# A change to a kernel

A Trainium2 kernel in Tile. Each change is traced through the code before it is run; then its result is given, and at the end why.

## The inputs

From the reference program:

~~~python
D_MODEL = 1024
BATCH = 1
SEQ = 1024
DEPTH = 2
CHUNK = 64
Q_BLOCK = 128
NORM_EPS = 1e-6
MLA_HEADS = 4
MLA_Q_RANK = 256
MLA_KV_RANK = 128
MLA_NOPE = 128
MLA_ROPE = 64
MLA_V = 128
MLA_WIDTH = MLA_HEADS * MLA_V
ROPE_THETA = 10000.0
SSD_HEADS = 8
SSD_HEAD_DIM = 64
SSD_WIDTH = SSD_HEADS * SSD_HEAD_DIM
SSD_GROUPS = 2
SSD_STATE = 128
SSD_CONV = 4
SSD_XBC = SSD_WIDTH + 2 * SSD_GROUPS * SSD_STATE
RWKV_HEADS = 8
RWKV_HEAD_DIM = 64
RWKV_WIDTH = RWKV_HEADS * RWKV_HEAD_DIM
DECAY_LORA = 64
ICLR_LORA = 64
DECAY_SCALE = 0.606531
GN_EPS = 64e-5
D_MIX = MLA_WIDTH + SSD_WIDTH + RWKV_WIDTH
IN_SPLIT_SIZES = (MLA_Q_RANK, MLA_KV_RANK, MLA_ROPE, MLA_WIDTH,
                  SSD_WIDTH, SSD_XBC, SSD_HEADS,
                  RWKV_WIDTH, RWKV_WIDTH, RWKV_WIDTH, DECAY_LORA, ICLR_LORA, RWKV_WIDTH)
D_IN = (MLA_Q_RANK + MLA_KV_RANK + MLA_ROPE + MLA_WIDTH + SSD_WIDTH + SSD_XBC + SSD_HEADS
        + 3 * RWKV_WIDTH + DECAY_LORA + ICLR_LORA + RWKV_WIDTH)
~~~

The reference program's inputs, by name, type and shape:

~~~text
x: float32 [1, 1024, 1024]
c: float32 [1, 1024]
positions: int32 [1, 1024]
ada_w: float32 [2, 1024, 3072]
ada_b: float32 [2, 3072]
norm_w: float32 [2, 1024]
w_in: float32 [2, 1024, 4680]
q_norm_w: float32 [2, 256]
w_uq: float32 [2, 256, 768]
kv_norm_w: float32 [2, 128]
w_ukv: float32 [2, 128, 1024]
conv_w: float32 [2, 4, 1024]
conv_b: float32 [2, 1024]
dt_bias: float32 [2, 8]
a_log: float32 [2, 8]
d_skip: float32 [2, 8]
ssd_norm_w: float32 [2, 512]
mu_rkv: float32 [2, 3, 512]
mu_w: float32 [2, 64]
mu_a: float32 [2, 64]
w0: float32 [2, 512]
w_lora_b: float32 [2, 64, 512]
a0: float32 [2, 512]
a_lora_b: float32 [2, 64, 512]
k_k: float32 [2, 512]
k_a: float32 [2, 512]
r_k: float32 [2, 8, 64]
lnx_w: float32 [2, 512]
lnx_b: float32 [2, 512]
w_out: float32 [2, 1536, 1024]
final_norm_w: float32 [1024]
~~~

## The kernel

This version passes the check below. Parts that the changes do not touch are left out, as marked.

~~~python
from contextlib import ExitStack
import concourse.bass as bass
import concourse.tile as tile
from concourse import bass_utils, mybir
from concourse._compat import with_exitstack
F32 = mybir.dt.float32
F32R = mybir.dt.float32r
I32 = mybir.dt.int32
AF = mybir.ActivationFunctionType
ALU = mybir.AluOpType
AX = mybir.AxisListType
L = 2
P = 128
KT = 8
HT = 512
NEG = -3.0e38
EPS = 1e-6
GN_EPS = 64e-5
DECAY = 0.606531
T_WA = 0
T_R, T_K, T_V, T_G = 1, 5, 9, 13
# ... lines 22 to 26 left out
T_GM = 33
N_TILES = 37
PP_NORM, PP_MUR, PP_MUK, PP_MUV, PP_MUWA = 0, 8, 12, 16, 20
# ... lines 30 to 32 left out
PP_QN, PP_KVN, PP_ADAB = 93, 95, 96
PP_DTB, PP_ALOG, PP_DSK, PP_FN = 120, 128, 136, 144
# ... lines 35 to 41 stand in the diff
    taps = taps or {}
    V, S, G, PE, SP = nc.vector, nc.scalar, nc.gpsimd, nc.tensor, nc.sync
    mark = taps.get("_mark", lambda x: None)
    if "_wrap" in taps:
        V, S, G, PE, SP = (taps["_wrap"](x) for x in (V, S, G, PE, SP))
    cpool = ctx.enter_context(tc.tile_pool(name="cpool", bufs=1))
    lpool = ctx.enter_context(tc.tile_pool(name="lpool", bufs=1))
    sm = ctx.enter_context(tc.tile_pool(name="sm", bufs=3))
    wp = ctx.enter_context(tc.tile_pool(name="wp", bufs=2))
    hp = ctx.enter_context(tc.tile_pool(name="hp", bufs=N_H2))
# ... lines 52 to 57 stand in the diff
    ctr = [0]
    def nm(s):
        ctr[0] += 1
        return f"{s}{ctr[0]}"
    def mk(pool, tag, dshape):
        def f(shape=dshape, dt=F32):
            return pool.tile(list(shape), dt, name=nm(tag), tag=tag)
        return f
    h2 = mk(hp, "h2", (P, HT))
# ... lines 67 to 79 stand in the diff
        return ap.bitcast(F32)
    def bc(ap, axis, n):
        u = ap.unsqueeze(axis)
# ... lines 83 to 85 left out
    def hs_(e):
        return slice(64 * e, 64 * e + 64)
# ... lines 88 to 94 left out
    ones = cst[:, C_ON:C_ON + 128]
# ... lines 96 to 103 left out
    S.activation(cth, craw, AF.Tanh, scale=0.5)
    V.scalar_tensor_tensor(cth, cth, 1.0, craw, op0=ALU.add, op1=ALU.mult)
    V.tensor_scalar(cact, cth, 0.5, None, op0=ALU.mult)
    rope_d = dr.tile([2, P, 1024], F32, name="rope_d", bufs=1)
    def make_rope():
# ... lines 109 to 114 left out
        kk = ru()
        V.tensor_scalar(kk, pos, 0.15915494309189535, 12582912.0, op0=ALU.mult, op1=ALU.add)
# ... lines 117 to 121 left out
        V.tensor_scalar(cc, pos, 1.5707963267948966, None, op0=ALU.add)
        V.tensor_scalar(kk, cc, 3.141592653589793, None, op0=ALU.is_gt)
        V.scalar_tensor_tensor(cc, kk, -6.283185307179586, cc, op0=ALU.mult, op1=ALU.add)
        for t in (pos, cc):
            V.tensor_scalar(t, t, pi, -pi, op0=ALU.min, op1=ALU.max)
            S.activation(t, t, AF.Sin)
# ... lines 128 to 160 stand in the diff
        SP.dma_start(pp, A["pp"][l])
        dp = lpool.tile([P, 96], F32, name=nm("dp"), tag="dp", bufs=2)
# ... lines 163 to 181 left out
        lora = lpool.tile([P, HT], F32, name=nm("lora"), tag="lora")
# ... lines 183 to 188 left out
        d["kc"] = dr.tile([4, 4, P, HT], F32, name=nm("kc"), tag="kc")
        d["kpc"] = dr.tile([2, P, HT], F32, name=nm("kpc"), tag="kpc")
        return d
    def ada(l, d):
        mark("ada")
        pp = d["pp"]
        md = lpool.tile([P, 24], F32, name=nm("md"), tag="md", bufs=2)
        for m in (1, 0, 2):
            acc = ru()
            for kt in range(KT):
                raw = wp.tile([P, 1024], F32, name=nm("wr"), tag="wr")
                SP.dma_start(raw, A["ada"][l, m, kt])
                if kt == 0:
# ... lines 202 to 208 stand in the diff
            V.tensor_tensor(o, pst[:, 0:8], pp[:, PP_ADAB + 8 * m:PP_ADAB + 8 * m + 8], op=ALU.add)
            if m == 1:
                V.scalar_tensor_tensor(o, o, 1.0, pp[:, PP_NORM:PP_NORM + 8], op0=ALU.add, op1=ALU.mult)
        d["B"], d["A"], d["gate"] = md[:, 0:8], md[:, 8:16], md[:, 16:24]
    def load_x(x_d, sl):
        xs = []
        for kt in range(KT):
            t = rt()
            SP.dma_start(t, x_d[:, kt, sl])
            xs.append(t)
# ... lines 219 to 229 stand in the diff
            t = xs[kt]
            V.tensor_tensor(t, t, pb, op=ALU.mult)
            V.tensor_scalar(t, t, d["A"][:, kt:kt + 1], d["B"][:, kt:kt + 1], op0=ALU.mult, op1=ALU.add)
# ... lines 233 to 237 left out
    def proj(pst, wh, wl, xh, xl, nk, w0=0, step=128):
        n = 3 * nk
        i = 0
        for kt in range(nk):
            ws = slice(w0 + kt * step, w0 + kt * step + 128)
# ... lines 243 to 252 stand in the diff
    def silu2(pst, dst, alloc):
        th = alloc()
        S.activation(th, pst, AF.Tanh, scale=0.5)
        V.scalar_tensor_tensor(dst, th, 1.0, pst, op0=ALU.add, op1=ALU.mult)
    def shifted(pst, d, muc, omc, hf, alloc):
        o = alloc()
        mu = d["pp"][:, muc:muc + 1]
        bnd = d["bnd"][:, omc:omc + 1]
        S.activation(o, pst, AF.Identity, scale=d["om"][:, omc:omc + 1])
        V.scalar_tensor_tensor(o[:, 1:HT], pst[:, 0:HT - 1], mu, o[:, 1:HT], op0=ALU.mult, op1=ALU.add)
        if hf == 0:
            V.tensor_scalar(bnd, pst[:, HT - 1:HT], mu, None, op0=ALU.mult)
        else:
# ... lines 266 to 289 stand in the diff
        G.tensor_scalar(lw, lw, -0.5 * DECAY, -0.5 * DECAY, op0=ALU.mult, op1=ALU.add)
        V.tensor_tensor_scan(lw, smask, lw, 0.0, op0=ALU.mult, op1=ALU.add)
        Pt = rt((P, 8, 65))
# ... lines 293 to 295 left out
        S.activation(iP, lw, AF.Exp, scale=-1.0)
        sq = lw
        S.activation(sq, k, AF.Square, scale=pp[:, PP_KK + p:PP_KK + p + 1])
# ... lines 299 to 301 left out
        V.tensor_tensor(m, m, k, op=ALU.mult)
        V.tensor_tensor(th, th, k, op=ALU.mult)
        bv = rk_()
        V.scalar_tensor_tensor(bv, r, pp[:, PP_RK + p:PP_RK + p + 1], m, op0=ALU.mult, op1=ALU.mult)
        BK = ru((P, 8, 2, 64))
        Ge = [ru((P, 8, 2, 64)) for _ in range(2)]
        for e in range(2):
            hs = hs_(e)
            V.tensor_tensor(BK[hs, :, e, :], c8(th)[hs], c8(iP)[hs], op=ALU.mult)
            G.tensor_tensor(BK[hs, :, 1 - e, :], c8(m)[hs], c8(iP)[hs], op=ALU.mult)
            V.scalar_tensor_tensor(Ge[e][hs, :, 0, :], c8(k)[hs], d["nkk"][hs, p:p + 1], Pt[hs, :, 0:64],
                                   op0=ALU.mult, op1=ALU.mult)
# ... lines 314 to 320 stand in the diff
        qd = dr.tile([4, 8, 32], F32, name=nm("qd"), tag="qd")
        for e in range(2):
# ... lines 323 to 329 stand in the diff
        Bm = rk_((P, 8, 64))
        for e in range(2):
# ... lines 332 to 338 stand in the diff
                       Ge[e][hs, 4 * g + c].rearrange("p a t -> p (a t)"))
                S.activation(Ar[hs, cs], pDv[hs, :, 0:64], AF.Copy)
                V.tensor_tensor(Bm[hs, cs], pDv[hs, :, 64:128], bc(minc[hs], 1, 4), op=ALU.mult)
                V.tensor_tensor(Ge[e][ks, cs].rearrange("p c a t -> p c (a t)"), pDv[ks],
# ... lines 343 to 355 stand in the diff
        for e in range(2):
# ... lines 357 to 368 stand in the diff
    def tinv(Ar, qd):
        mark("tinv")
        ad = dr.tile([4, 8, 32, 32], F32, name=nm("ad"), tag="ad")
# ... lines 372 to 384 left out
        iqs = s1(8, "iqs")
        iqm = s1(32, "iqm")
        V.tensor_tensor(iqm.rearrange("p (m s) -> p m s", s=4), iq.rearrange("p (m s) -> p m s", s=4),
# ... lines 388 to 402 stand in the diff
            SP.dma_start(td[:, :, s], TT[32 * s:32 * s + 32])
        T = rk_((P, 8, 64))
        G.memset(T, 0.0)
        tdv = td.rearrange("(a c) m s t -> a (m s) c t", c=8)
# ... lines 407 to 416 stand in the diff
        qb = [slice(64 * e + 32, 64 * e + 64) for e in range(2)]
# ... lines 418 to 422 left out
        for c in range(8):
            for e in range(2):
                mm(w2[qa[e], c], Ws[qb[e], c], T[qb[e], c, 32:64])
        for e in range(2):
            S.activation(T[qa[e], :, 32:64], w2[qa[e]], AF.Copy)
# ... lines 428 to 434 stand in the diff
            if hf == 0:
                V.memset(X[hs, 0, hs], 0.0)
            else:
                V.tensor_copy(X[hs, 0, hs], St[hs, p])
        Y = rk_((P, 8, 64))
# ... lines 440 to 448 stand in the diff
            Z = s1(64, "Z")
            S.activation(Z, pc[:, 0:64], AF.Copy)
# ... lines 451 to 461 stand in the diff
                if dst is not None:
                    V.scalar_tensor_tensor(dst, pc[hs, 128:192], PC[hs, c:c + 1], sp_[hs], op0=ALU.mult, op1=ALU.add)
# ... lines 464 to 470 stand in the diff
        mark("rtail")
        pp = d["pp"]
        mu = s1(8, "mu")
# ... lines 474 to 487 stand in the diff
        pTv = pT.rearrange("p (c t) -> p c t", c=4)
# ... lines 489 to 492 left out
        V.scalar_tensor_tensor(YT, YT, pp[:, PP_LNW + p:PP_LNW + p + 1], u["bv"], op0=ALU.mult, op1=ALU.add)
        V.scalar_tensor_tensor(YT, YT, pp[:, PP_LNB + p:PP_LNB + p + 1], u["sg"], op0=ALU.add, op1=ALU.mult)
        SP.dma_start(yd[2, p], YT)
    def ssd_dt(d, dtT):
# ... lines 497 to 503 stand in the diff
        xx, u, z, z2, q, dt, dA, ac = (sp[:, i] for i in range(8))
# ... lines 505 to 508 left out
        S.activation(u, u, AF.Exp, scale=-1.0)
        V.tensor_scalar(z, u, 2.0, None, op0=ALU.add)
        V.reciprocal(z, z)
        V.tensor_tensor(z, z, u, op=ALU.mult)
        V.tensor_tensor(z2, z, z, op=ALU.mult)
# ... lines 514 to 516 left out
        V.scalar_tensor_tensor(q, q, 1.0, z, op0=ALU.add, op1=ALU.mult)
# ... lines 518 to 524 stand in the diff
        ae = s1(2, "ae")
        V.tensor_copy(ae[0:32], aT[0:32, 63:128:64])
        accd = dr.tile([32, 128], F32, name=nm("accd"), tag="accd")
# ... lines 528 to 534 stand in the diff
        cd = sm.tile([P, 4, 8, 2], F32, name=nm("cd"), tag="cd", bufs=1)
# ... lines 536 to 538 left out
        y.update(dt=v4(dt), ac=v4(ac), e=v4(u), cd=cd, accd=accd)
        return y
    def conv(pst, d, fi, hf):
# ... lines 542 to 548 left out
        acc = b2()
        cw = [d["cvh"][:, 8 + 4 * fi + j:9 + 4 * fi + j] for j in range(4)]
        S.activation(acc, pst, AF.Identity, scale=cw[3], bias=d["cvh"][:, fi:fi + 1])
# ... lines 552 to 558 left out
    def ssd(l, d, H, hf, yd, kpe):
        pp = d["pp"]
        pst = inproj(l, T_KD, H)
        dtT = b2()
# ... lines 563 to 568 stand in the diff
        for g in range(2):
# ... lines 570 to 575 stand in the diff
            src = s["accd"].rearrange("(j h) t -> j h t", j=4)
            for par in range(2):
# ... lines 578 to 586 left out
                S.activation(ABs[i], ABs[i], AF.Exp)
# ... lines 588 to 594 stand in the diff
                h2s = slice(4 * g + 2 * i, 4 * g + 2 * i + 2)
                for q in range(2):
                    js = slice(2 * q, 2 * q + 2)
                    V.tensor_tensor(xdt[q][:, :, 2 * i:2 * i + 2], pv[:, js], bc(s["dt"][:, js, h2s], 3, 64), op=ALU.mult)
# ... lines 599 to 610 stand in the diff
                    cs = slice(128 * j + 64 * par, 128 * j + 64 * par + 64)
                    mm(pcv[hs_(par), j], u["B"][:, cs], u["C"][:, cs])
# ... lines 613 to 618 left out
            for j2 in range(2):
# ... lines 620 to 641 stand in the diff
                    for h in range(4):
                        for par in range(2):
                            rows = hs_(par)
# ... lines 645 to 652 left out
                else:
# ... lines 654 to 670 stand in the diff
            for g in range(2):
                V.scalar_tensor_tensor(t[:, 256 * g:256 * g + 256], pT[:, 256 * g:256 * g + 256], 0.5,
# ... lines 673 to 676 left out
        V.tensor_scalar(ss, ss, 1.0 / 512, EPS, op0=ALU.mult, op1=ALU.add)
        G.tensor_tensor(ss, ss, nhalf[:, 0:4], op=ALU.pow)
# ... lines 679 to 685 stand in the diff
            V.tensor_tensor(o.rearrange("p (f t) -> p f t", f=4), pT.rearrange("p (f t) -> p f t", f=4),
# ... lines 687 to 733 stand in the diff
            S.activation(sw[64 * b:64 * b + 32], src[64 * b + 32:64 * b + 64], AF.Copy)
            S.activation(sw[64 * b + 32:64 * b + 64], src[64 * b:64 * b + 32], AF.Copy)
# ... lines 736 to 809 stand in the diff
                Ps = [[], []]
                for a in range(2):
                    qb = 2 * qp + a
                    qs = slice(128 * qb, 128 * qb + 128)
                    n = 128 * (qb + 4 * hf + 1)
                    nb = (n + HT - 1) // HT
                    mx = s1(2, "mx")
# ... lines 817 to 830 stand in the diff
                        banks.append((pst, w))
                    sc = m["sq"][:, qb:qb + 1]
# ... lines 833 to 843 left out
                    rs = s1(1, "rsm")
# ... lines 845 to 853 stand in the diff
                            if last and kk == 1 and a == 0:
# ... lines 855 to 859 left out
                    ph, pl = b2(dt=F32R), b2(dt=F32R)
# ... lines 861 to 865 left out
                    for kk in range(2):
                        a0 = 128 if (last and kk == 1) else 0
# ... lines 868 to 908 stand in the diff
            xs = load_x(x_in, sl)
            if l > 0 and hf == 0:
                ada(l, d)
            H = make_h(d, xs, norm_stat(xs))
# ... lines 913 to 946 stand in the diff
    import numpy as np
# ... lines 948 to 973 left out
    rope = uq[..., 128:].reshape(2, 2, 128, 2, 128).transpose(0, 2, 3, 1, 4)
# ... lines 975 to 980 left out
    pp = [t(i["norm_w"])] + [t(i["mu_rkv"][:, j]) for j in range(3)]
# ... lines 982 to 1022 left out
~~~

## The check

Each version is built for the chip and then run in the instruction-level simulator with its race detector on. The run must end, and the outputs must be finite and agree with the reference within bounds. A version can fail by a data race, a semaphore race, a deadlock, NaN or inf, wrong values, a read of memory that it has not written, or a refusal by the build. The simulator fills memory that was never written with NaN and refuses most reads of bytes that still belong to an earlier tile. Tile gives a tile its slot at its first write; tiles of one tag take their slots in the order in which the code first writes them, while other ready work may be reordered; a deadlock over slots is found when the kernel is built.

## Change 1, to the kernel above

~~~diff
--- before.py
+++ after.py
@@ -35,7 +35,9 @@
 NPP = 152
 C_ID, C_MD, C_SM, C_BO, C_ON, C_IF, C_SG, C_W0, C_S4 = 0, 128, 256, 768, 896, 1024, 1025, 1026, 1282
 NCST = 1286
-N_H2, N_RU, N_RK, N_RT, N_B2 = 16, 11, 11, 12, 21
+N_H2, N_RU, N_RK, N_RT, N_RQ, N_B2 = 16, 8, 8, 9, 3, 29
+PSB = dict(ra=2, ch=1, mf=2, tf=1, sc=2)
+BUD = (50, 65, 65, 55)
 @with_exitstack
 def hybrid_layers_kernel(ctx: ExitStack, tc: tile.TileContext, A, out, taps=None):
     nc = tc.nc
@@ -52,6 +54,7 @@
     rup = ctx.enter_context(tc.tile_pool(name="rup", bufs=N_RU))
     rkp = ctx.enter_context(tc.tile_pool(name="rkp", bufs=N_RK))
     rtp = ctx.enter_context(tc.tile_pool(name="rtp", bufs=N_RT))
+    rqp = ctx.enter_context(tc.tile_pool(name="rqp", bufs=N_RQ))
     bp = ctx.enter_context(tc.tile_pool(name="bp", bufs=N_B2))
     dr = ctx.enter_context(tc.tile_pool(name="dr", bufs=2, space=bass.MemoryType.DRAM))
     ps = ctx.enter_context(tc.tile_pool(name="ps", bufs=2, space=bass.MemoryType.PSUM))
@@ -67,13 +70,14 @@
     ru = mk(rup, "ru", (P, 1024))
     rk_ = mk(rkp, "rk", (P, HT))
     rt = mk(rtp, "rt", (P, HT))
+    rq = mk(rqp, "rq", (P, HT))
     b2 = mk(bp, "b2", (P, HT))
     def s1(n, tag=None, bufs=None):
         if bufs:
             return sm.tile([P, n], F32, name=nm("s"), tag=tag or f"s{n}", bufs=bufs)
         return sm.tile([P, n], F32, name=nm("s"), tag=tag or f"s{n}")
     def bank(tag):
-        return ps.tile([P, HT], F32, name=nm("ps"), tag=tag)
+        return ps.tile([P, HT], F32, name=nm("ps"), tag=tag, bufs=PSB.get(tag, 2))
     def mm(o, lhsT, rhs, start=True, stop=True):
         PE.matmul(o, lhsT, rhs, start=start, stop=stop)
     def f32(ap):
@@ -128,33 +132,39 @@
         V.tensor_scalar(pos, pos, cst[:, C_SG:C_SG + 1], None, op0=ALU.mult)
         SP.dma_start(rope_d[0], cc)
         SP.dma_start(rope_d[1], pos)
+    def wt(tag, dt=F32):
+        return wp.tile([P, 1024], dt, name=nm(tag), tag=tag)
     def split_w(src):
-        raw = wp.tile([P, 1024], F32, name=nm("wr"), tag="wr")
+        raw, hi, lo = wt("wr"), wt("wh", F32R), wt("wl", F32R)
         SP.dma_start(raw, src)
-        lo = wp.tile([P, 1024], F32R, name=nm("wl"), tag="wl")
-        hi = wp.tile([P, 1024], F32R, name=nm("wh"), tag="wh")
         S.activation(hi, raw, AF.Copy)
         G.tensor_tensor(lo, raw, f32(hi), op=ALU.subtract)
         return hi, lo
-    def rms_fin(acc, mean_scale, eps):
-        pst = bank("tr")
-        for j in range(4):
-            mm(pst[:, j:j + 1], acc[:, 128 * j:128 * j + 128], ones[:, 0:1])
-        r = s1(4)
-        V.tensor_scalar(r, pst[:, 0:4], mean_scale, eps, op0=ALU.mult, op1=ALU.add)
+    def rms_fin(parts, mean_scale, eps, tag="tf"):
+        pst = bank(tag)
+        n = len(parts)
+        sqs = []
+        for i, part in enumerate(parts):
+            sq = part()
+            sqs.append(sq)
+            for j in range(4):
+                mm(pst[:, 8 * j + i:8 * j + i + 1], sq[:, 128 * j:128 * j + 128], ones[:, 0:1])
+        r = s1(4, "rms" + tag, 2)
+        V.tensor_reduce(r, pst[:, 0:32].rearrange("p (j i) -> p j i", i=8)[:, :, 0:n], axis=AX.X, op=ALU.add)
+        V.tensor_scalar(r, r, mean_scale, eps, op0=ALU.mult, op1=ALU.add)
         G.tensor_tensor(r, r, nhalf[:, 0:4], op=ALU.pow)
         return r
     def rows_bcast(r, pb, dg):
         V.tensor_tensor(dg.rearrange("p (j t) -> p j t", j=4), bc(ident, 1, 4), bc(r, 2, 128), op=ALU.mult)
         mm(pb, ones, dg)
-    def sumsq(xs, alloc):
-        acc = alloc()
-        S.activation(acc, xs[0], AF.Square)
-        for kt in range(1, KT):
-            t = alloc()
-            S.activation(t, xs[kt], AF.Square)
-            (V if kt % 2 else G).tensor_tensor(acc, acc, t, op=ALU.add)
-        return acc
+    def squares(xs, alloc):
+        def f(x):
+            def g():
+                t = alloc()
+                S.activation(t, x, AF.Square)
+                return t
+            return g
+        return [f(x) for x in xs]
     def layer_params(l):
         mark("params")
         pp = lpool.tile([P, NPP], F32, name=nm("pp"), tag="pp", bufs=2)
@@ -202,7 +212,7 @@
                     V.tensor_scalar(acc, raw, cact[:, 0:1], None, op0=ALU.mult)
                 else:
                     V.scalar_tensor_tensor(acc, raw, cact[:, kt:kt + 1], acc, op0=ALU.mult, op1=ALU.add)
-            pst = bank("tr")
+            pst = bank("tf")
             for j in range(8):
                 mm(pst[:, j:j + 1], acc[:, 128 * j:128 * j + 128], ones[:, 0:1])
             o = md[:, 8 * m:8 * m + 8]
@@ -219,11 +229,11 @@
         return xs
     def norm_stat(xs):
         mark("h")
-        return rms_fin(sumsq(xs, rt), 1.0 / 1024, EPS)
+        return rms_fin(squares(xs, rt), 1.0 / 1024, EPS, "ra")
     def make_h(d, xs, r):
         mark("h")
         hh, hl = [], []
-        pb = bank("sc")
+        pb = bank("ra")
         rows_bcast(r, pb, rt())
         for kt in range(KT):
             a, b = h2(dt=F32R), h2(dt=F32R)
@@ -243,10 +253,10 @@
             for w, x in ((wh, xh), (wh, xl), (wl, xh)):
                 mm(pst, w[:, ws], x[kt], start=(i == 0), stop=(i == n - 1))
                 i += 1
-    def inproj(l, ti, H):
+    def inproj(l, ti, H, tag="mf"):
         mark("inproj")
         wh, wl = split_w(A["w_in"][l, ti])
-        pst = bank("mm")
+        pst = bank(tag)
         proj(pst, wh, wl, H[0], H[1], KT)
         mark("evac")
         return pst
@@ -266,24 +276,24 @@
             V.tensor_tensor(o[:, 0:1], o[:, 0:1], bnd, op=ALU.add)
         return o
     def rwkv_in(l, d, H, hf):
-        wa = shifted(inproj(l, T_WA, H), d, PP_MUWA, 12, hf, rk_)
+        wa = shifted(inproj(l, T_WA, H, "ra"), d, PP_MUWA, 12, hf, rk_)
         S.activation(wa[0:64], wa[0:64], AF.Tanh)
         return wa
     def c8(ap):
         return ap.rearrange("p (c t) -> p c t", c=8)
     def rwkv_unit(l, d, H, hf, p, wa, yd):
         pp = d["pp"]
-        r = shifted(inproj(l, T_R + p, H), d, PP_MUR + p, p, hf, rt)
-        k = shifted(inproj(l, T_K + p, H), d, PP_MUK + p, 4 + p, hf, rt)
-        v = shifted(inproj(l, T_V + p, H), d, PP_MUV + p, 8 + p, hf, rt)
+        r = shifted(inproj(l, T_R + p, H, "ra"), d, PP_MUR + p, p, hf, rt)
+        k = shifted(inproj(l, T_K + p, H, "ra"), d, PP_MUK + p, 4 + p, hf, rt)
+        v = shifted(inproj(l, T_V + p, H, "ra"), d, PP_MUV + p, 8 + p, hf, rt)
         mark("rprep")
         u = {}
         fs = slice(128 * p, 128 * p + 128)
-        pw = bank("tr")
+        pw = bank("ra")
         mm(pw, d["lora"][0:64, fs], wa[0:64])
         lw = rt()
         S.activation(lw, pw, AF.Tanh, scale=0.5, bias=d["w0a0h"][:, p:p + 1])
-        pa = bank("tr")
+        pa = bank("ra")
         mm(pa, d["lora"][64:128, fs], wa[64:128])
         th = rt()
         S.activation(th, pa, AF.Tanh, scale=0.5, bias=d["w0a0h"][:, 4 + p:5 + p])
@@ -314,7 +324,7 @@
             V.tensor_tensor(Ge[e][hs, :, 1, :], c8(r)[hs], Pt[hs, :, 1:65], op=ALU.mult)
         PC = s1(8, "PC")
         V.tensor_copy(PC, Pt[:, :, 64])
-        pq = bank("tr")
+        pq = bank("ra")
         mm(pq[0:2, :], bones[:, 0:128:64], sq)
         qr = rt()
         S.activation(qr[0:2], pq[0:2], AF.Copy)
@@ -323,7 +333,7 @@
             qv = qr[e:e + 1].rearrange("o (c b t) -> o c b t", c=8, b=2)
             for b in range(2):
                 SP.dma_start(qd[2 * e + b].unsqueeze(0), qv[:, :, b])
-        pbn = bank("tr")
+        pbn = bank("ra")
         mm(pbn, bones, bv)
         V.tensor_tensor(bv, pbn, v, op=ALU.mult)
         Ar = rk_((P, 8, 64))
@@ -332,7 +342,7 @@
             hs, ks = hs_(e), hs_(1 - e)
             for g in range(2):
                 cs = slice(4 * g, 4 * g + 4)
-                pD = bank("tr")
+                pD = bank("ra")
                 pDv = pD.rearrange("p (c t) -> p c t", c=4)
                 for c in range(4):
                     mm(pDv[:, c], BK[hs, 4 * g + c].rearrange("p a t -> p (a t)"),
@@ -343,13 +353,12 @@
                                 bc(mD[ks], 1, 4), op=ALU.mult)
         BT = ru((P, 8, 128))
         for g in range(2):
-            pT = bank("tr")
+            pT = bank("ra")
             for c in range(4):
                 PE.transpose(pT[:, 128 * c:128 * c + 128], BK[:, 4 * g + c].rearrange("p a t -> p (a t)"), ident)
             S.activation(BT[:, 4 * g:4 * g + 4], pT.rearrange("p (c t) -> p c t", c=4), AF.Copy)
         X = ru((P, 8, 128))
-        X2 = ru((P, 8, 128))
-        pT = bank("tr")
+        pT = bank("ra")
         for c in range(4):
             PE.transpose(pT[:, 128 * c:128 * c + 128], v[:, 128 * c:128 * c + 128], ident)
         pTv = pT.rearrange("p (c t) -> p c t", c=4)
@@ -357,12 +366,11 @@
             for par in range(2):
                 src = pTv[hs_(par), :, hs_(e)]
                 S.activation(X[hs_(1 - e), par::2, hs_(e)], src, AF.Copy)
-                S.activation(X2[hs_(1 - e), par::2, hs_(e)], src, AF.Copy)
-        u.update(PC=PC, G=Ge, bv=bv, Bm=Bm, BT=BT, X=X, X2=X2)
+        u.update(PC=PC, G=Ge, bv=bv, Bm=Bm, BT=BT, X=X)
         u["T"] = tinv(Ar, qd)
         mark("sg")
         sg = rk_()
-        silu2(inproj(l, T_G + p, H), sg, rt)
+        silu2(inproj(l, T_G + p, H, "ra"), sg, rt)
         u["sg"] = sg
         Y = chain(d, u, hf, p)
         tail(d, p, u, Y, yd, hf)
@@ -388,15 +396,15 @@
                         bc(sel4, 1, 8), op=ALU.mult)
         V.tensor_reduce(iqs, iqm.rearrange("p (m s) -> p m s", s=4), axis=AX.X, op=ALU.add)
         V.tensor_tensor(Q, Q, bc(iq, 1, 32), op=ALU.mult)
-        W = rt((P, 32, 8))
+        W = rq((P, 32, 8))
         S.activation(W.rearrange("p t m -> p (t m)"), w0c, AF.Copy)
-        tmp = rt((P, 2, 256))
+        tmp = rq((P, 2, 256))
         for k in range(31):
             n, m = 31 - k, k // 4 + 1
             tv = tmp[:, k % 2, 0:n * m].rearrange("p (a b) -> p a b", a=n)
             V.tensor_tensor(tv, bc(Q[:, k, k + 1:32], 2, m), bc(W[:, k, 0:m], 1, n), op=ALU.mult)
             V.tensor_tensor(W[:, k + 1:32, 0:m], W[:, k + 1:32, 0:m], tv, op=ALU.add)
-        TT = rt((P, 8, 32))
+        TT = rq((P, 8, 32))
         V.tensor_tensor(TT, W.rearrange("p t m -> p m t"), bc(iqs, 2, 32), op=ALU.mult)
         td = dr.tile([32, 8, 4, 32], F32, name=nm("td"), tag="td")
         for s in range(4):
@@ -407,10 +415,10 @@
         for e in range(2):
             for b in range(2):
                 SP.dma_start(T[64 * e + 32 * b:64 * e + 32 * b + 32, :, 32 * b:32 * b + 32], tdv[2 * e + b])
-        T1 = rt((P, 8, 32))
+        T1 = rq((P, 8, 32))
         V.transpose(T1, T[:, :, 0:32])
-        Ws = rt((P, 8, 32))
-        pm = bank("tr")
+        Ws = rq((P, 8, 32))
+        pm = bank("ch")
         w1 = pm[:, 0:256].rearrange("p (c t) -> p c t", c=8)
         w2 = pm[:, 256:512].rearrange("p (c t) -> p c t", c=8)
         qa = [slice(64 * e, 64 * e + 32) for e in range(2)]
@@ -428,7 +436,7 @@
         return T
     def chain(d, u, hf, p):
         mark("chain")
-        X, X2, BT, Bm, T, Ge, PC = (u[k] for k in ("X", "X2", "BT", "Bm", "T", "G", "PC"))
+        X, BT, Bm, T, Ge, PC = (u[k] for k in ("X", "BT", "Bm", "T", "G", "PC"))
         St = d["St"]
         for e in range(2):
             hs = hs_(e)
@@ -440,9 +448,11 @@
         for c in range(8):
             pc = bank("ch")
             sp_ = s1(64, "SP")
+            X2 = s1(128, "X2", 2)
             for e in range(2):
-                hs = hs_(e)
+                hs, ks = hs_(e), hs_(1 - e)
                 G.tensor_scalar(sp_[hs], X[hs, c, hs], PC[hs, c:c + 1], None, op0=ALU.mult)
+                G.tensor_copy(X2[ks, hs], X[ks, c, hs])
             for e in range(2):
                 hs = hs_(e)
                 mm(pc[hs, 0:64], Ge[e][:, c, 0], X[:, c, hs])
@@ -451,11 +461,11 @@
             for e in range(2):
                 hs = hs_(e)
                 mm(pc[hs, 64:128], T[hs, c], Z[hs])
-            S.activation(X2[0:64, c, 0:64], pc[0:64, 64:128], AF.Copy)
-            V.tensor_copy(X2[64:128, c, 64:128], pc[64:128, 64:128])
+            S.activation(X2[0:64, 0:64], pc[0:64, 64:128], AF.Copy)
+            V.tensor_copy(X2[64:128, 64:128], pc[64:128, 64:128])
             for e in range(2):
                 hs = hs_(e)
-                mm(pc[hs, 128:192], BT[:, c, hs], X2[:, c, hs])
+                mm(pc[hs, 128:192], BT[:, c, hs], X2[:, hs])
             for e in range(2):
                 hs = hs_(e)
                 dst = X[hs, c + 1, hs] if c < 7 else (St[hs, p] if hf == 0 else None)
@@ -464,7 +474,7 @@
             for e in range(2):
                 hs = hs_(e)
                 mm(pc[hs, 192:256], Ge[e][:, c, 1], X[:, c, hs], stop=False)
-                mm(pc[hs, 192:256], Bm[hs, c], X2[hs, c, hs], start=False)
+                mm(pc[hs, 192:256], Bm[hs, c], X2[hs, hs], start=False)
             S.activation(Y[:, c], pc[:, 192:256], AF.Copy)
         return Y
     def tail(d, p, u, Y, yd, hf):
@@ -474,14 +484,14 @@
         V.tensor_reduce(mu, Y, axis=AX.X, op=ALU.add)
         V.tensor_scalar(mu, mu, -1.0 / 64, None, op0=ALU.mult)
         V.tensor_tensor(Y, Y, bc(mu, 2, 64), op=ALU.add)
-        sq = rt((P, 8, 64))
+        sq = rq((P, 8, 64))
         S.activation(sq, Y, AF.Square)
         rs = s1(8, "rs")
         V.tensor_reduce(rs, sq, axis=AX.X, op=ALU.add)
         V.tensor_scalar(rs, rs, 1.0 / 64, GN_EPS, op0=ALU.mult, op1=ALU.add)
         G.tensor_tensor(rs, rs, nhalf, op=ALU.pow)
         V.tensor_tensor(Y, Y, bc(rs, 2, 64), op=ALU.mult)
-        pT = bank("tr")
+        pT = bank("ch")
         for c in range(4):
             PE.transpose(pT[:, 128 * c:128 * c + 128], Y[:, 2 * c:2 * c + 2].rearrange("p c i -> p (c i)"), ident)
         YT = sq.rearrange("p c t -> p (c t)")
@@ -497,7 +507,7 @@
         mark("ssd_dt")
         pp = d["pp"]
         y = {}
-        pst = bank("tr")
+        pst = bank("tf")
         for j in range(4):
             PE.transpose(pst[:, 8 * j:8 * j + 8], dtT[64:72, 128 * j:128 * j + 128], ident[64:72, 64:72])
         sp = sm.tile([P, 8, 32], F32, name=nm("dts"), tag="dts", bufs=1)
@@ -518,7 +528,7 @@
         V.tensor_scalar(xx, xx, 0.0, None, op0=ALU.max)
         V.scalar_tensor_tensor(dt, q, 2.0, xx, op0=ALU.mult, op1=ALU.add)
         V.tensor_tensor(v4(dA), v4(dt), bc(d["a"], 1, 4), op=ALU.mult)
-        pst = bank("tr")
+        pst = bank("tf")
         PE.transpose(pst[0:32, 0:128], dA, ident)
         aT = sm.tile([P, 128], F32, name=nm("aT"), tag="aT", bufs=1)
         V.tensor_tensor_scan(aT[0:32], smask[0:32, 0:128], pst[0:32, 0:128], 0.0, op0=ALU.mult, op1=ALU.add)
@@ -528,7 +538,7 @@
         aed = dr.tile([1, 64], F32, name=nm("aed"), tag="aed")
         SP.dma_start(accd, aT[0:32])
         SP.dma_start(aed.rearrange("o (a b) -> (o a) b", b=2), ae[0:32])
-        pst = bank("tr")
+        pst = bank("tf")
         PE.transpose(pst[:, 0:32], aT[0:32], ident[0:32, 0:32])
         V.tensor_copy(ac, pst[:, 0:32])
         S.activation(u, ac, AF.Exp)
@@ -563,6 +573,7 @@
         S.activation(kpe[0:64], pst[0:64], AF.Copy)
         S.activation(dtT[64:72], pst[64:72], AF.Copy)
         s = ssd_dt(d, dtT)
+        yield 6
         dsk = pp[:, PP_DSK:PP_DSK + 8]
         ys = [None, None]
         jt = slice(0, 4)
@@ -570,6 +581,7 @@
             u = {}
             for key, fi in (("xa", 2 * g), ("xb", 2 * g + 1), ("B", 4 + g), ("C", 6 + g)):
                 u[key] = conv(inproj(l, T_XBC + fi, H), d, fi, hf)
+                yield 5
             mark("ssd")
             hh = slice(4 * g, 4 * g + 4)
             ABs = [b2((P, 2, 4, 64)) for _ in range(2)]
@@ -588,7 +600,7 @@
             S.activation(de, de, AF.Exp)
             xdt, xD, xde = ([b2((P, 2, 4, 64)) for _ in range(2)] for _ in range(3))
             for i, key in enumerate(("xa", "xb")):
-                pT = bank("tr")
+                pT = bank("tf")
                 for j in range(4):
                     PE.transpose(pT[:, 128 * j:128 * j + 128], u[key][:, 128 * j:128 * j + 128], ident)
                 pv = pT.rearrange("p (j h t) -> p j h t", j=4, h=2)
@@ -599,12 +611,12 @@
                     V.tensor_tensor(xD[q][:, :, 2 * i:2 * i + 2], pv[:, js], bc(bc(dsk[:, h2s], 1, 2), 3, 64), op=ALU.mult)
             for q in range(2):
                 G.tensor_tensor(xde[q], xdt[q], bc(de[:, 2 * q:2 * q + 2], 3, 64), op=ALU.mult)
-            pT = bank("tr")
+            pT = bank("tf")
             for j in range(4):
                 PE.transpose(pT[:, 128 * j:128 * j + 128], u["B"][:, 128 * j:128 * j + 128], ident)
             Bt = b2((P, 4, 128))
             S.activation(Bt, pT.rearrange("p (j t) -> p j t", j=4), AF.Copy)
-            pcb = bank("tr")
+            pcb = bank("tf")
             pcv = pcb[:, 0:256].rearrange("p (j t) -> p j t", j=4)
             for j in range(4):
                 for par in range(2):
@@ -620,22 +632,23 @@
                 pyo = bank("sc")
                 pov = pyo.rearrange("p (j x) -> p j x", j=2)
                 for j in (2 * j2, 2 * j2 + 1):
+                    pst = bank("tf")
                     for par in range(2):
                         c = 8 * hf + 2 * j + par
                         rows = hs_(par)
                         cs = slice(128 * j + 64 * par, 128 * j + 64 * par + 64)
                         if c > 0:
                             mm(pov[rows, j % 2], u["C"][:, cs], d["Sg"][g])
-                        pst = bank("ch")
-                        mm(pst[:, 0:256], Bt[rows, j], xde[j2][rows, j % 2].rearrange("p h t -> p (h t)"))
+                        po = pst[:, 256 * par:256 * par + 256]
+                        mm(po, Bt[rows, j], xde[j2][rows, j % 2].rearrange("p h t -> p (h t)"))
                         Sn = d["Sg"][g]
                         if c > 0:
                             G.tensor_tensor(Sn.rearrange("p (h t) -> p h t", h=4),
                                             Sn.rearrange("p (h t) -> p h t", h=4),
                                             bc(s["cd"][:, j, hh, par], 2, 64), op=ALU.mult)
-                            V.tensor_tensor(Sn, Sn, pst[:, 0:256], op=ALU.add)
+                            V.tensor_tensor(Sn, Sn, po, op=ALU.add)
                         else:
-                            V.tensor_copy(Sn, pst[:, 0:256])
+                            V.tensor_copy(Sn, po)
                 pyd = bank("sc")
                 pdv = pyd.rearrange("p (j h t) -> p j h t", j=2, h=4)
                 for j in range(2):
@@ -654,17 +667,20 @@
                     V.tensor_tensor(y, pov4, ev, op=ALU.mult)
                 V.tensor_tensor(y, y, pdv, op=ALU.add)
                 G.tensor_tensor(y, y, xD[j2], op=ALU.add)
+                yield 6
+                mark("ssd")
         zt = []
         for f in range(4):
             z = b2()
             silu2(inproj(l, T_Z + f, H), z, b2)
             zt.append(z)
+            yield 5
         mark("ssdtail")
-        ss = s1(4, "ss")
+        ss = s1(4, "ssb", 2)
         yz = []
         for j in range(4):
             cs = slice(128 * j, 128 * j + 128)
-            pT = bank("tr")
+            pT = bank("tf")
             for f in range(4):
                 PE.transpose(pT[:, 128 * f:128 * f + 128], zt[f][:, cs], ident)
             t = b2()
@@ -679,7 +695,7 @@
         for j in range(4):
             t = yz[j]
             V.tensor_scalar(t, t, ss[:, j:j + 1], None, op0=ALU.mult)
-            pT = bank("tr")
+            pT = bank("tf")
             for f in range(4):
                 PE.transpose(pT[:, 128 * f:128 * f + 128], t[:, 128 * f:128 * f + 128], ident)
             o = b2()
@@ -687,47 +703,41 @@
                             bc(pp[:, PP_SNW:PP_SNW + 4], 2, 128), op=ALU.mult)
             SP.dma_start(yd[1].rearrange("f p t -> p f t")[:, :, 128 * j:128 * j + 128],
                          o.rearrange("p (f t) -> p f t", f=4))
+        yield 4
     def split(src_ap, hi, lo, scale=1.0, eng=None):
         S.activation(hi, src_ap, AF.Copy, scale=scale)
         if scale == 1.0:
             (eng or V).tensor_tensor(lo, src_ap, f32(hi), op=ALU.subtract)
         else:
             V.scalar_tensor_tensor(lo, src_ap, scale, f32(hi), op0=ALU.mult, op1=ALU.subtract)
-    def mla_latent(l, d, H, gd):
+    def mla_latent(l, d, H, gd, m):
         pp = d["pp"]
-        m = {}
         qh, ql = [b2(dt=F32R) for _ in range(2)], [b2(dt=F32R) for _ in range(2)]
-        m["sq"] = s1(4, "sqs")
-        sq = None
+        m["sq"] = s1(4, "sqs", 2)
+        sq = []
         for f in range(2):
             pst = inproj(l, T_Q + f, H)
             w = pp[:, PP_QN + f:PP_QN + f + 1]
             S.activation(qh[f], pst, AF.Identity, scale=w)
             V.scalar_tensor_tensor(ql[f], pst, w, f32(qh[f]), op0=ALU.mult, op1=ALU.subtract)
+            yield 5
             t = b2()
             S.activation(t, pst, AF.Square)
-            if f == 0:
-                sq = t
-            else:
-                G.tensor_tensor(t, t, sq, op=ALU.add)
-                r = rms_fin(t, 1.0 / 256, EPS)
+            sq.append(t)
+            if f == 1:
+                r = rms_fin([lambda: sq[0], lambda: sq[1]], 1.0 / 256, EPS)
                 V.tensor_scalar(m["sq"], r, 192.0 ** -0.5, None, op0=ALU.mult)
         kvh, kvl = b2(dt=F32R), b2(dt=F32R)
         pst = inproj(l, T_KV, H)
         t, t2 = b2(), b2()
         S.activation(t2, pst, AF.Square)
         S.activation(t, pst, AF.Identity, scale=pp[:, PP_KVN:PP_KVN + 1])
-        r = rms_fin(t2, 1.0 / 128, EPS)
-        pb = bank("tr")
+        r = rms_fin([lambda: t2], 1.0 / 128, EPS)
+        pb = bank("tf")
         rows_bcast(r, pb, t2)
         V.tensor_tensor(t, t, pb, op=ALU.mult)
         split(t, kvh, kvl, eng=G)
-        for f in range(4):
-            o = b2()
-            silu2(inproj(l, T_GM + f, H), o, b2)
-            SP.dma_start(gd[f], o)
         m.update(qh=qh, ql=ql, kvh=kvh, kvl=kvl)
-        return m
     def rope_apply(src, n, cos, sin, tmp):
         sw = b2()
         for b in range(n // 64):
@@ -736,74 +746,80 @@
         V.tensor_tensor(tmp[0:n], src[0:n], cos[0:n], op=ALU.mult)
         G.tensor_tensor(sw[0:n], sw[0:n], sin[0:n], op=ALU.mult)
         V.tensor_tensor(tmp[0:n], tmp[0:n], sw[0:n], op=ALU.add)
-    def mla(l, d, m, kpe, hf, gd, yd):
+    def mla(l, d, H, m, kpe, hf, gd, yd):
         mark("rope")
         sl = slice(HT * hf, HT * hf + HT)
         cos, sin = b2(), b2()
         SP.dma_start(cos, rope_d[0, :, sl])
         SP.dma_start(sin, rope_d[1, :, sl])
-        KH, KL = ru(dt=F32R), ru(dt=F32R)
-        QS = [b2(dt=F32R) for _ in range(4)]
-        wr, wh, wl = b2(), b2(dt=F32R), b2(dt=F32R)
-        SP.dma_start(wr, A["w_rope"][l])
-        split(wr, wh, wl, eng=G)
+        KH, KL = [None, None], [None, None]
+        for a in range(hf + 1):
+            KH[a], KL[a] = b2(dt=F32R), b2(dt=F32R)
         if hf == 1:
-            G.dma_start(KH[:, 0:HT], d["kpc"][0])
-            G.dma_start(KL[:, 0:HT], d["kpc"][1])
+            G.dma_start(KH[0], d["kpc"][0])
+            G.dma_start(KL[0], d["kpc"][1])
         t = b2()
         rope_apply(kpe, 64, cos, sin, t)
-        S.activation(KH[0:64, sl], t[0:64], AF.Copy)
-        S.activation(KH[64:128, sl], t[0:64], AF.Copy)
-        V.tensor_tensor(KL[0:64, sl], t[0:64], f32(KH[0:64, sl]), op=ALU.subtract)
-        V.tensor_tensor(KL[64:128, sl], t[0:64], f32(KH[0:64, sl]), op=ALU.subtract)
+        S.activation(KH[hf][0:64], t[0:64], AF.Copy)
+        S.activation(KH[hf][64:128], t[0:64], AF.Copy)
+        V.tensor_tensor(KL[hf][0:64], t[0:64], f32(KH[hf][0:64]), op=ALU.subtract)
+        V.tensor_tensor(KL[hf][64:128], t[0:64], f32(KH[hf][0:64]), op=ALU.subtract)
         if hf == 0:
-            SP.dma_start(d["kpc"][0], f32(KH[:, 0:HT]))
-            SP.dma_start(d["kpc"][1], f32(KL[:, 0:HT]))
-        for rti in range(2):
-            pst = bank("mm")
-            proj(pst, wh, wl, m["qh"], m["ql"], 2, w0=256 * rti)
-            t = b2()
-            rope_apply(pst, 128, cos, sin, t)
-            q0, q1 = QS[2 * rti], QS[2 * rti + 1]
-            S.activation(q0[0:64], t[0:64], AF.Copy)
-            V.tensor_tensor(q0[64:128], t[0:64], f32(q0[0:64]), op=ALU.subtract)
-            S.activation(q1[64:128], t[64:128], AF.Copy)
-            V.tensor_tensor(q1[0:64], t[64:128], f32(q1[64:128]), op=ALU.subtract)
+            SP.dma_start(d["kpc"][0], f32(KH[0]))
+            SP.dma_start(d["kpc"][1], f32(KL[0]))
+        QS = []
         for h in range(4):
+            if h % 2 == 0:
+                mark("rope")
+                if h > 0:
+                    cos, sin = b2(), b2()
+                    SP.dma_start(cos, rope_d[0, :, sl])
+                    SP.dma_start(sin, rope_d[1, :, sl])
+                wr, wh, wl = wt("wr"), wt("wh", F32R), wt("wl", F32R)
+                SP.dma_start(wr[:, 0:512], A["w_rope"][l])
+                split(wr[:, 0:512], wh[:, 0:512], wl[:, 0:512], eng=G)
+                pst = bank("mf")
+                proj(pst, wh, wl, m["qh"], m["ql"], 2, w0=128 * h)
+                t = b2()
+                rope_apply(pst, 128, cos, sin, t)
+                q0, q1 = b2(dt=F32R), b2(dt=F32R)
+                S.activation(q0[0:64], t[0:64], AF.Copy)
+                V.tensor_tensor(q0[64:128], t[0:64], f32(q0[0:64]), op=ALU.subtract)
+                S.activation(q1[64:128], t[64:128], AF.Copy)
+                V.tensor_tensor(q1[0:64], t[64:128], f32(q1[64:128]), op=ALU.subtract)
+                QS += [q0, q1]
+                yield 4
+            o = b2()
+            silu2(inproj(l, T_GM + h, H), o, b2)
+            SP.dma_start(gd[h], o)
+            yield 5
             mark("mlaproj")
-            wr, wh, wl = b2(), b2(dt=F32R), b2(dt=F32R)
-            SP.dma_start(wr, A["w_mla"][l, h])
-            split(wr, wh, wl, eng=G)
+            wr, wh, wl = wt("wr"), wt("wh", F32R), wt("wl", F32R)
+            SP.dma_start(wr[:, 0:512], A["w_mla"][l, h])
+            split(wr[:, 0:512], wh[:, 0:512], wl[:, 0:512], eng=G)
             qh, ql = b2(dt=F32R), b2(dt=F32R)
-            kh, kl = ru(dt=F32R), ru(dt=F32R)
-            vh, vl = ru((P, 8, 128), F32R), ru((P, 8, 128), F32R)
-            vs = slice(4 * hf, 4 * hf + 4)
-            def fl(t):
-                return t[:, 0:4].rearrange("p j x -> p (j x)")
+            kh, kl, vh, vl = ([b2(dt=F32R) for _ in range(hf + 1)] for _ in range(4))
             if hf == 1:
-                G.dma_start(kh[:, 0:HT], d["kc"][h, 0])
-                G.dma_start(kl[:, 0:HT], d["kc"][h, 1])
-                G.dma_start(fl(vh), d["kc"][h, 2])
-                G.dma_start(fl(vl), d["kc"][h, 3])
-            pst = bank("mm")
+                for i, t in enumerate((kh, kl, vh, vl)):
+                    G.dma_start(t[0], d["kc"][h, i])
+            pst = bank("mf")
             proj(pst, wh, wl, m["qh"], m["ql"], 2)
             split(pst, qh, ql)
-            pst = bank("mm")
+            pst = bank("mf")
             proj(pst, wh, wl, [m["kvh"]], [m["kvl"]], 1, w0=256)
-            split(pst, kh[:, sl], kl[:, sl])
-            pst = bank("mm")
+            split(pst, kh[hf], kl[hf])
+            pst = bank("mf")
             for j in range(4):
                 cs = slice(128 * j, 128 * j + 128)
                 o = pst[:, cs]
                 mm(o, m["kvh"][:, cs], wh[:, 384:512], stop=False)
                 mm(o, m["kvh"][:, cs], wl[:, 384:512], start=False, stop=False)
                 mm(o, m["kvl"][:, cs], wh[:, 384:512], start=False)
-            split(pst.rearrange("p (j x) -> p j x", j=4), vh[:, vs], vl[:, vs])
+            split(pst, vh[hf], vl[hf])
             if hf == 0:
-                SP.dma_start(d["kc"][h, 0], f32(kh[:, 0:HT]))
-                SP.dma_start(d["kc"][h, 1], f32(kl[:, 0:HT]))
-                SP.dma_start(d["kc"][h, 2], f32(fl(vh)))
-                SP.dma_start(d["kc"][h, 3], f32(fl(vl)))
+                for i, t in enumerate((kh, kl, vh, vl)):
+                    SP.dma_start(d["kc"][h, i], f32(t[0]))
+            yield 5
             mark("attn")
             for qp in range(2):
                 nk = 2 * (qp + 2 * hf) + 2
@@ -817,14 +833,14 @@
                     banks = []
                     for b in range(nb):
                         w = min(HT, n - HT * b)
-                        ks = slice(HT * b, HT * b + w)
+                        ks = slice(0, w)
                         pst = bank("sc")
                         o = pst[:, 0:w]
-                        mm(o, qh[:, qs], kh[:, ks], stop=False)
-                        mm(o, qh[:, qs], kl[:, ks], start=False, stop=False)
-                        mm(o, ql[:, qs], kh[:, ks], start=False, stop=False)
-                        mm(o, QS[h][:, qs], KH[:, ks], start=False, stop=False)
-                        mm(o, QS[h][:, qs], KL[:, ks], start=False)
+                        mm(o, qh[:, qs], kh[b][:, ks], stop=False)
+                        mm(o, qh[:, qs], kl[b][:, ks], start=False, stop=False)
+                        mm(o, ql[:, qs], kh[b][:, ks], start=False, stop=False)
+                        mm(o, QS[h][:, qs], KH[b][:, ks], start=False, stop=False)
+                        mm(o, QS[h][:, qs], KL[b][:, ks], start=False)
                         if b == nb - 1:
                             V.memset(pst[0:64, w - 64:w], NEG)
                         V.tensor_reduce(mx[:, b:b + 1], o, axis=AX.X, op=ALU.max)
@@ -845,9 +861,9 @@
                     V.reciprocal(rs, sums[:, 0:1])
                     for pt, w in Ps[a]:
                         V.tensor_scalar(pt[:, 0:w], pt[:, 0:w], rs, None, op0=ALU.mult)
-                pav = bank("mm")
+                pav = bank("mf")
                 for k in range(0, nk, 2):
-                    pT = bank("tr")
+                    pT = bank("tf")
                     last = k == nk - 2
                     for kk in range(2):
                         for a in range(2):
@@ -868,41 +884,76 @@
                         cs = slice(256 * kk + a0, 256 * kk + 256)
                         o = pav[:, a0:256]
                         st, en = (k + kk == 0), (last and kk == 1)
-                        mm(o, vh[:, k + kk], ph[:, cs], start=st, stop=False)
-                        mm(o, vh[:, k + kk], pl[:, cs], start=False, stop=False)
-                        mm(o, vl[:, k + kk], ph[:, cs], start=False, stop=en)
+                        vt, vc = (k + kk) // 4, slice(128 * ((k + kk) % 4), 128 * ((k + kk) % 4) + 128)
+                        mm(o, vh[vt][:, vc], ph[:, cs], start=st, stop=False)
+                        mm(o, vh[vt][:, vc], pl[:, cs], start=False, stop=False)
+                        mm(o, vl[vt][:, vc], ph[:, cs], start=False, stop=en)
                 gt = sm.tile([P, 256], F32, name=nm("gt"), tag="gt", bufs=1)
                 qsl = slice(256 * qp, 256 * qp + 256)
                 SP.dma_start(gt, gd[h][:, qsl])
                 V.tensor_tensor(gt, gt, pav[:, 0:256], op=ALU.mult)
                 SP.dma_start(yd[0, h][:, qsl], gt)
-    def outproj(l, d, yd, br, xo):
+                yield 2 * (hf + 1)
+    def outproj(l, d, x_in, yd, sl, store):
         mark("ysplit")
-        yh, yl = [], []
-        scale = 1.0 if br == 1 else 0.5
-        for kt in range(4):
-            a, b = h2(dt=F32R), h2(dt=F32R)
-            t = rt()
-            SP.dma_start(t, yd[br, kt])
-            split(t, a, b, scale=scale, eng=G)
-            yh.append(a)
-            yl.append(b)
-        mark("outproj")
-        for j in range(4):
-            wh, wl = split_w(A["w_out"][l, br, j])
-            for n in range(2):
-                f = 2 * j + n
-                pst = bank("mm")
-                proj(pst, wh, wl, yh, yl, 4, w0=512 * n)
-                V.scalar_tensor_tensor(xo[f], pst, d["gate"][:, f:f + 1], xo[f], op0=ALU.mult, op1=ALU.add)
+        xo = []
+        first = True
+        for br in (1, 0, 2):
+            yh, yl = [], []
+            scale = 1.0 if br == 1 else 0.5
+            for kt in range(4):
+                t, a, b = b2(), b2(dt=F32R), b2(dt=F32R)
+                SP.dma_start(t, yd[br, kt])
+                split(t, a, b, scale=scale, eng=G)
+                yh.append(a)
+                yl.append(b)
+            for j in range(4):
+                mark("outproj")
+                wh, wl = split_w(A["w_out"][l, br, j])
+                for n in range(2):
+                    f = 2 * j + n
+                    if first:
+                        t = b2()
+                        V.tensor_copy(t[:, 0:1], f32(yh[3][:, 0:1]))
+                        SP.dma_start(t, x_in[:, f, sl])
+                        xo.append(t)
+                    pst = bank("mf")
+                    proj(pst, wh, wl, yh, yl, 4, w0=512 * n)
+                    V.scalar_tensor_tensor(xo[f], pst, d["gate"][:, f:f + 1], xo[f], op0=ALU.mult, op1=ALU.add)
+                    if br == 2 and store is not None:
+                        SP.dma_start(store[:, f, sl], xo[f])
+                yield 5
+            first = False
+        if store is None:
+            mark("final")
+            r = rms_fin(squares(xo, rt), 1.0 / 1024, EPS)
+            pb = bank("sc")
+            rows_bcast(r, pb, rt())
+            for kt in range(KT):
+                t = rt()
+                V.scalar_tensor_tensor(t, xo[kt], d["pp"][:, PP_FN + kt:PP_FN + kt + 1], pb, op0=ALU.mult, op1=ALU.mult)
+                SP.dma_start(out[:, kt, sl], t)
+    def filler(l, d, H, hf, gd, yd, prev):
+        kpe = b2()
+        yield from ssd(l, d, H, hf, yd, kpe)
+        if prev is not None:
+            yield from outproj(*prev)
+        m = {}
+        yield from mla_latent(l, d, H, gd, m)
+        yield from mla(l, d, H, m, kpe, hf, gd, yd)
+    def run(gen, budget):
+        used = 0
+        for c in gen:
+            used += c
+            if used >= budget:
+                return
     x_in = A["x"]
-    ds = []
+    prev = None
     for l in range(L):
         d = layer_params(l)
         if l == 0:
             ada(l, d)
             make_rope()
-        ds.append(d)
         x_out = dr.tile([P, KT, 1024], F32, name=nm("x_d"), bufs=1) if l + 1 < L else None
         for hf in range(2):
             sl = slice(HT * hf, HT * hf + HT)
@@ -913,34 +964,17 @@
             yd = dr.tile([3, 4, P, HT], F32, name=nm("yd"), tag="yd")
             gd = dr.tile([4, P, HT], F32, name=nm("gd"), tag="gd")
             wa = rwkv_in(l, d, H, hf)
+            fill = filler(l, d, H, hf, gd, yd, prev)
             for p in range(4):
                 rwkv_unit(l, d, H, hf, p, wa, yd)
-            kpe = b2()
-            ssd(l, d, H, hf, yd, kpe)
-            m = mla_latent(l, d, H, gd)
-            mla(l, d, m, kpe, hf, gd, yd)
+                run(fill, BUD[2 * l + hf])
+            run(fill, 1e9)
             if f"yd{l}" in taps:
                 for br in range(3):
                     SP.dma_start(taps[f"yd{l}"][br, :, :, sl], yd[br])
-            xo = [h2() for _ in range(KT)]
-            for kt in range(KT):
-                SP.dma_start(xo[kt], x_in[:, kt, sl])
-            outproj(l, d, yd, 2, xo)
-            outproj(l, d, yd, 1, xo)
-            outproj(l, d, yd, 0, xo)
-            if x_out is not None:
-                for kt in range(KT):
-                    SP.dma_start(x_out[:, kt, sl], xo[kt])
-            else:
-                mark("final")
-                r = rms_fin(sumsq(xo, rt), 1.0 / 1024, EPS)
-                pb = bank("sc")
-                rows_bcast(r, pb, rt())
-                for kt in range(KT):
-                    t = rt()
-                    V.scalar_tensor_tensor(t, xo[kt], d["pp"][:, PP_FN + kt:PP_FN + kt + 1], pb, op0=ALU.mult, op1=ALU.mult)
-                    SP.dma_start(out[:, kt, sl], t)
+            prev = (l, d, x_in, yd, sl, x_out)
         x_in = x_out
+    run(outproj(*prev), 1e9)
 _OFF = dict(q_lat=0, kv_lat=256, k_pe=384, g_mla=448, z=960, xbc=1472, dt=2496, r=2504, k=3016, v=3528,
             w_lo=4040, a_lo=4104, g_rwkv=4168)
 def _layout(i):
~~~

### Trace

1. Hunks in order.
- Pools: ru 11→8, rk 11→8, rt 12→9, new rq 3, b2 21→29. PSUM tags ra2, ch1, mf2, tf1, sc2.
- `rms_fin`: one column per part, then a reduce. `sumsq` becomes `squares`.
- rwkv banks move to ra, tinv and tail banks to ch, their tiles to rq. X2 becomes a per-chunk `s1(128,"X2",2)`.
- ssd, mla_latent and mla become generators on tf, mf and sc. The ssd state matmuls of both `par` share one tf bank.
- mla: K/V/rope caches move from ru to b2 lists, weights to wp, gate projection into the head loop.
- outproj is deferred into the next half's filler, on b2 tiles.

2. Space. PSUM 2+1+2+1+2 = 8 banks, equal to the limit. SBUF per partition: ru -12 KiB, rk -6, rt -6, rq +6, b2 +16, X2 +1. Net about -1 KiB; Pt (2080 B) sizes rt slots in both versions.

3. Deferred store against the next layer's load. `prev` for (l=0, hf=0) is emitted in the filler of (0,1) and writes `x_out[:, f, 0:512]`, before `load_x` of (1,0). `prev` for (0,1) is emitted in the filler of (1,0), before `load_x` of (1,1) reads columns 512:1024. The tuple carries the old `x_in`, `d` and `yd`. `pp` and `md` have bufs=2. `run(fill, 1e9)` completes `yd[0]` first. Breaking the `for` in `run` leaves the generator resumable. Every read follows its write.

4. `rms_fin`. Columns 8j+i for i<n are written, and the reduce reads `[:, :, 0:n]` only. A `start` matmul clears bits, not data, as the Trainium skill page "PSUM — Partial Sum Buffer" states, and no column accumulates. In `norm_stat` xs holds 8 rt slots and the squares cycle through slot 9. Each square is read by four matmuls that need only an ra bank. `dg` takes slot 9 afterwards. 9 suffices.

5. rt in rwkv_unit. Printed tiles r, k, v, lw, th, Pt, qr, plus iP and m whose allocation lines are left out: at most 9. r, k, th are dead before qr is needed by anything later. ru: BK, Ge×2, BT, X = 5 per unit; a second unit stalls only on the earlier chain. rk: wa, bv, Ar, Bm, T, sg, Y = 7 of 8.

6. rq in tinv: W, tmp, TT fill 3. T1 needs W's slot, freed after `V.tensor_tensor(TT, W...)`. Ws takes a freed slot. Q's allocation is left out. Tail `sq` follows. No cycle appears. X2: GpSimd writes the off-diagonal blocks from SBUF X, legal; ACT/DVE write the diagonals; `X2[:, hs]` is then fully written.

7. Accumulation groups across a yield. In mla_latent the yield falls after `proj` closed its group, and rwkv uses only ra and ch. `pst` stays held in mf slot, second slot free for f=1. `pav` accumulates in mf while pT cycles tf: separate banks. Yields in attention come after `pav` is read.

8. tf with one slot. `rms_fin` pst is released after the reduce, before `pb = bank("tf")`. In the final block the rms bank is tf and `pb` is sc. Each transposed bank is read before the next one is written. No two tf tiles are live together in printed lines; `pcb`'s reader is left out but precedes the j2 loop.

9. b2 in outproj, 29 slots. Live at entry: kpe (read later in mla) = 1. br=1: yh/yl 8, transient t, xo 8 → 17. br=0: 8 new split tiles while the old 8 drain → 25 plus t's. The old 8 depend only on earlier work, so they release. The `tensor_copy(t[:, 0:1], yh[3])` reads a written tile and is overwritten by the DMA, ordered as a write after write.

10. b2 in mla at hf=1. Long-lived: m 6, KH/KL 4, QS up to 4, head tiles 2+8 = 24. Ps: n up to 1024, two banks for each a, up to 4 tiles if b2 (allocation left out) → 28. ph, pl would make 30 > 29. Resolved: at h=3 QS[0..2] are already dead, and m tiles die after that head's projections. Worst head is h=2 after the rope step: m 6, KH/KL 4, q2 and q3, 10, Ps 4, ph/pl 2 = 28. It fits, but cache DMAs for h=3 are first writes with no data dependency. Tiles of one tag are first written in code order, so they come after ph/pl of h=2. Tight; a build deadlock stays possible.

11. Rope indices. h=0 gives w0=0 and h=2 gives w0=256, matching the old `256*rti`. `proj` slices reach 512, inside the written `[:, 0:512]`. `kh[b][:, 0:w]` matches block b; `vt, vc` match old `vh[:, k+kk]`. wp order stays wr, wh, wl for each use.

12. The ssd state matmuls. Old code: `pst = bank("ch")` inside the `par` loop, a fresh tile per par. New code: one `pst = bank("tf")` per j, with `mm(po, Bt[rows, j], xde[j2][rows, j % 2]...)`. par=0 has operands on partitions 0:64, output all 128 partitions, columns 0:256. par=1 has operands on partitions 64:128, output columns 256:512 of the same bank. These are different row tiles. The PSUM page warns that two TensorE writes from different row tiles into one bank and quadrant collide. Tile gives two TensorE instructions queue order only, which is not enough across row tiles.

13. Does anything order them? Tile's bank tracker serializes different engines within the tensor. DVE reads po(0) in `V.tensor_tensor(Sn, Sn, po, ...)` or `tensor_copy`. The par=1 matmul writes the same bank, so it waits on that DVE read, which waits on the par=0 matmul's completion. Also, `mm(pov[rows...], C, Sg)` for par=1 sits before it in the code and reads Sg, written by that DVE op; c>0 always holds for par=1. The scheduler might reorder, but the bank edge holds directly. The two row-tile writes are separated by semaphores.

14. Bits in that bank: the par=1 `start` clears bits over the bank, while po(0) has already been read. Values unaffected.

15. `pm = bank("ch")` and the chain's row-tile matmuls write column-disjoint quadrants: e=0 rows 0:64 to partitions 0:64, e=1 to 64:128. Different quadrants, so no collision. The single ch slot cycles pm, pc×8, pT sequentially.

16. wp coupling between rwkv and filler: first writes go in code order, and every dependency points backwards in code order, so slots release. The final block's rt tiles: squares transient, dg, t; xo in b2.

17. Weighing. No fault is certain on the printed lines. The riskiest new access is the shared tf bank in ssd, closed by the DVE read `V.tensor_tensor(Sn, Sn, po, op=ALU.add)`. The largest remaining risk is a slot deadlock at build in b2, rq or rt, where allocations of b2 and rt are left out and counts sit at 28 of 29, 3 of 3 and 9 of 9. The forecast is a pass, with deadlock next.

Verdict before the run: it passes the check (chance of passing: 57 in 100).

### Result

The version passed the check.

## Why change 1 passed

A near version deadlocked:

~~~text
DeadlockException: Deadlock detected!
Tile rt58_271 (needed by I-272, InstActivation from kernel.py::159) is waiting for a slot of tag 'rt' of pool 'rtp' (bufs=9); all of that tag's slots are held by rt49_253, rt50_255, rt51_257, rt52_259, rt53_261, rt54_263, rt55_265, rt56_267, rt57_269.
Tile lora1983_10241 (needed by I-10242, InstDMACopy from kernel.py::187) is waiting for a slot of tag 'lora' of pool 'lpool' (bufs=1); all of that tag's slots are held by lora5_114.
Tile wr148_741 (needed by I-744, InstDMACopy from kernel.py::139) is waiting for a slot of tag 'wr' of pool 'wp' (bufs=2); all of that tag's slots are held by wr102_460, wr97_425.
[cut]
~~~

From that version to this one (the hunks that bear on the fault; 4 others are left out):

~~~diff
--- before.py
+++ after.py
@@ -141,10 +141,16 @@
         G.tensor_tensor(lo, raw, f32(hi), op=ALU.subtract)
         return hi, lo
-    def rms_fin(acc, mean_scale, eps, tag="tf"):
+    def rms_fin(parts, mean_scale, eps, tag="tf"):
         pst = bank(tag)
-        for j in range(4):
-            mm(pst[:, j:j + 1], acc[:, 128 * j:128 * j + 128], ones[:, 0:1])
+        n = len(parts)
+        sqs = []
+        for i, part in enumerate(parts):
+            sq = part()
+            sqs.append(sq)
+            for j in range(4):
+                mm(pst[:, 8 * j + i:8 * j + i + 1], sq[:, 128 * j:128 * j + 128], ones[:, 0:1])
         r = s1(4, "rms" + tag, 2)
-        V.tensor_scalar(r, pst[:, 0:4], mean_scale, eps, op0=ALU.mult, op1=ALU.add)
+        V.tensor_reduce(r, pst[:, 0:32].rearrange("p (j i) -> p j i", i=8)[:, :, 0:n], axis=AX.X, op=ALU.add)
+        V.tensor_scalar(r, r, mean_scale, eps, op0=ALU.mult, op1=ALU.add)
         G.tensor_tensor(r, r, nhalf[:, 0:4], op=ALU.pow)
         return r
@@ -152,12 +158,12 @@
         V.tensor_tensor(dg.rearrange("p (j t) -> p j t", j=4), bc(ident, 1, 4), bc(r, 2, 128), op=ALU.mult)
         mm(pb, ones, dg)
-    def sumsq(xs, alloc):
-        acc = alloc()
-        S.activation(acc, xs[0], AF.Square)
-        for kt in range(1, KT):
-            t = alloc()
-            S.activation(t, xs[kt], AF.Square)
-            (V if kt % 2 else G).tensor_tensor(acc, acc, t, op=ALU.add)
-        return acc
+    def squares(xs, alloc):
+        def f(x):
+            def g():
+                t = alloc()
+                S.activation(t, x, AF.Square)
+                return t
+            return g
+        return [f(x) for x in xs]
     def layer_params(l):
         mark("params")
@@ -224,5 +230,5 @@
     def norm_stat(xs):
         mark("h")
-        return rms_fin(sumsq(xs, rt), 1.0 / 1024, EPS, "ra")
+        return rms_fin(squares(xs, rt), 1.0 / 1024, EPS, "ra")
     def make_h(d, xs, r):
         mark("h")
~~~

The tightest place was tag `rt`, cut from 12 slots to 9. `load_x` writes 8 `rt` tiles, which stay held until `make_h` scales them by the result of `norm_stat`. One slot is left for the statistic.

The rule comes from the code and the check's statement on slots: a tile takes a slot at its first write, and a wait that only work depending on the waiting tile can end is a build deadlock.

The near version ran `rms_fin(sumsq(xs, rt), ...)`. `acc = alloc()` took the ninth slot, and the first `t = alloc()` needed a tenth. `acc` cannot finish without `t`, and `xs` cannot be released without `acc`. The message matches: rt58_271, needed by the activation I-272, waits on nine holders, rt49_253 to rt57_269, numbered in a row as the 8 `xs` and `acc` are allocated; line 159 of that version is `S.activation(t, xs[kt], AF.Square)`. The `lora` and `wr` waits likely follow from this. No program was built.

`sumsq` stood in the passing kernel, where 12 slots covered the 10 needed.

Here `squares` defers each allocation. `sq = part()` writes one square, whose only readers are the four `mm(pst[:, 8 * j + i:8 * j + i + 1], ...)`, which need no further `rt` tile. The sum is held in PSUM columns and taken by `V.tensor_reduce`, so the peak is 8 + 1 = 9. A chip run: not run.

The trace in hindsight. Step 4 decided it: 8 `xs` plus one cycling square.

Step 5, "at most 9": `silu2(..., sg, rt)` allocates one more `rt` tile per unit, so the unit allocates ten, though not all are held together. Step 6, "T1 needs W's slot": `tmp` is last read in the loop, before `TT` reads `W`, so `T1` does not need `W`'s slot. Step 15, "e=0 rows 0:64 to partitions 0:64": `mm(w2[qa[e], c], Ws[qb[e], c], ...)` uses rows 32:64 to partitions 0:32, and `Ge[e][:, c, 0]` uses all 128 rows. Step 16, dependencies point backwards, "so slots release": the near version's pointed backwards too and it deadlocked; release needs each last reader reachable without a slot that only work depending on that reader can free.

Steps 5 (iP, m), 6 (Q), 8 (`pcb`), 10 (Ps) and 15 (`w1`) rested on left-out lines. The result settles the slot doubts in b2, rq and rt, and the tf ordering for the simulator only.

To carry over. When a change cuts a pool tag's `bufs`, count for each helper that allocates from it the tiles held until the helper's result is used, plus the helper's accumulator and temporary live together. If that sum exceeds `bufs`, the build deadlocks, as 8 + 2 did against 9 here.
